# Forward pass of a retention, latent attention and gated delta network

A Trainium2 kernel in Tile, and a series of changes to it. Each change is traced through the code, then its result is given.

`dense` is the common loop: it loads a group of weight blocks, splits them into high and low F32R parts, runs three matmuls per 128-row block into a PSUM tile for each half of the tokens, and hands that tile to a callback. Two first-layer blocks are followed by `second_block`, which runs an `ffn`, the `mixer` and a second `ffn`. In `mixer` the `mla` generator does the latent attention over four head pairs and `gdn` the delta recurrence, while gates and partial outputs pass through DRAM tiles such as `g_dram`, `z_dram` and `ya_dram`. ScalarE evaluates Tanh, Exp and copies, VectorE and GpSimd do the elementwise work, and the sync queue issues the DMAs. Tile generates the semaphores from the recorded accesses, and tiles of one tag take its slots in written order.

## The inputs

The reference program's inputs, by name, type and shape:

~~~text
x: float32 [1, 512, 1024]
meta: float32 [16, 1024]
pre_norm_g: float32 [2, 1024]
w_in: float32 [2, 1024, 12288]
b_in: float32 [2, 12288]
conv_w: float32 [2, 3, 1024]
conv_b: float32 [2, 1024]
w_conv_out: float32 [2, 1024, 1024]
ret_gn_g: float32 [2, 2048]
w_ret_out: float32 [2, 2048, 1024]
w_o: float32 [2, 1024, 1024]
post_norm_g: float32 [2, 1024]
meta_tokens_2: float32 [16, 1024]
ffn1_norm_2: float32 [1, 1024]
ffn1_w_gate_2: float32 [1, 1024, 2816]
ffn1_w_up_2: float32 [1, 1024, 2816]
ffn1_w_down_2: float32 [1, 2816, 1024]
mix_norm_2: float32 [1, 1024]
w_in_2: float32 [1, 1024, 4528]
q_norm_2: float32 [1, 256]
w_uq_2: float32 [1, 256, 768]
kv_norm_2: float32 [1, 128]
w_ukv_2: float32 [1, 128, 1024]
w_mla_o_2: float32 [1, 512, 1024]
conv_w_2: float32 [1, 4, 1536]
a_log_2: float32 [1, 8]
dt_bias_2: float32 [1, 8]
gdn_norm_2: float32 [1, 64]
w_gdn_o_2: float32 [1, 512, 1024]
w_out_2: float32 [1, 1024, 1024]
ffn2_norm_2: float32 [1, 1024]
ffn2_w_gate_2: float32 [1, 1024, 2816]
ffn2_w_up_2: float32 [1, 1024, 2816]
ffn2_w_down_2: float32 [1, 2816, 1024]
final_norm_2: float32 [1024]
~~~

## The kernel

This version passes the check below. Parts that the changes do not touch are left out, as marked.

~~~python
import math
from contextlib import ExitStack
import numpy as np
import concourse.bass as bass
import concourse.tile as tile
from concourse import mybir
F32 = mybir.dt.float32
F32R = mybir.dt.float32r
I32 = mybir.dt.int32
AF = mybir.ActivationFunctionType
ALU = mybir.AluOpType
P = 128
D = 1024
KD = D // P
NM = 16
SEQ = 512
T = NM + SEQ
FULL = ((0, 272), (272, 256))
LATE = ((16, 256), (272, 256))
DEPTH = 2
NRH = 4
NB1 = 96
EPS = 1e-6
GN_EPS = 1e-5
MAGIC = 0x5F3759DF
C_PRE, C_BIN, C_CW, C_CB, C_GN, C_POST = 0, 8, 104, 128, 136, 152
C_L = 160
E_F1, E_MIX, E_F2, E_FIN, E_QN, E_KVN, E_CW, E_GN, E_ALOG, E_DT = 0, 8, 16, 24, 32, 34, 35, 83, 84, 85
E_N = 86
A_ROW = 96
B_ROW = 64
class Ctx:
    pass
def f32(ap):
    return ap.bitcast(F32)
def split(nc, hi, lo, src, scale=None):
    if scale is None:
        nc.scalar.activation(hi, src, AF.Copy)
        nc.vector.tensor_tensor(lo, src, f32(hi), ALU.subtract)
    else:
        nc.scalar.activation(hi, src, AF.Copy, scale=scale)
        nc.vector.scalar_tensor_tensor(lo, src, scale, f32(hi), ALU.mult, ALU.subtract)
def rsqrt(g, out, t, v, iters=3):
    nc = g.nc
    nc.vector.tensor_scalar(t.bitcast(I32), v.bitcast(I32), 1, None, ALU.logical_shift_right)
    nc.vector.tensor_scalar(out.bitcast(I32), t.bitcast(I32), -1, MAGIC, ALU.mult, ALU.add)
    for _ in range(iters):
        nc.vector.scalar_tensor_tensor(t, out, -0.5, out, ALU.mult, ALU.mult)
        nc.vector.tensor_tensor(t, t, v, ALU.mult)
        nc.vector.scalar_tensor_tensor(out, t, 1.5, out, ALU.add, ALU.mult)
def load_block(g, src, kt, slot):
    nc = g.nc
    hp, lp, rp, n = slot
    raw = rp.tile([P, KD, P], F32, tag="wraw", name="wraw")
    nc.sync.dma_start(raw[:, :kt, :], src)
    hi = hp.tile([P, KD, P], F32R, tag="whi", name="whi", bufs=n)
    lo = lp.tile([P, KD, P], F32R, tag="wlo", name="wlo", bufs=n)
    split(nc, hi[:, :kt, :], lo[:, :kt, :], raw[:, :kt, :])
    return hi, lo
def dense(g, jobs, halves, group, slots):
    nc = g.nc
    i = 0
    sizes = group if isinstance(group, (list, tuple)) else None
    gi = 0
    while i < len(jobs):
        n = sizes[min(gi, len(sizes) - 1)] if sizes else group
        gi += 1
        part = jobs[i : i + n]
        i += n
        w = [load_block(g, j[0], j[1], slots[k % len(slots)]) for k, j in enumerate(part)]
        for h in range(len(halves)):
            for job, (hi, lo) in zip(part, w):
                src, kt, x, consume = job[:4]
                t0, tn = (job[4] if len(job) > 4 else halves)[h]
                ps = g.ps.tile([P, 512], F32, tag="mm", name="mm", bufs=g.mm_bufs)
                o = ps[:, :tn]
                for k in range(kt):
                    xh, xl = x[k]
                    xs = slice(t0, t0 + tn)
                    nc.tensor.matmul(o, hi[:, k, :], xl[:, xs], start=k == 0, stop=False)
                    nc.tensor.matmul(o, hi[:, k, :], xh[:, xs], start=False, stop=False)
                    nc.tensor.matmul(o, lo[:, k, :], xh[:, xs], start=False, stop=k == kt - 1)
                consume(h, t0, tn, o)
def norm_rstd(g, pool, sacc, tn, dim, eps):
    nc = g.nc
    ps = g.ps.tile([P, 512], F32, tag="ax", name="ax", bufs=g.ax_bufs)
    nc.tensor.matmul(ps[:, :tn], g.ones, sacc, start=True, stop=True)
    v = pool.tile([P, 272], F32, tag="nv", name="nv")
    y = pool.tile([P, 272], F32, tag="ny", name="ny")
    t = pool.tile([P, 272], F32, tag="nsq", name="nt", bufs=2)
    nc.vector.tensor_scalar(v[:, :tn], ps[:, :tn], 1.0 / dim, eps, ALU.mult, ALU.add)
    rsqrt(g, y[:, :tn], t[:, :tn], v[:, :tn])
    return y[:, :tn]
def sum_squares(g, pool, srcs, tn, eng=None):
    nc = g.nc
    acc = pool.tile([P, 272], F32, tag="nacc", name="nacc")
    for k, s in enumerate(srcs):
        if k == 0:
            nc.scalar.activation(acc[:, :tn], s, AF.Square)
        else:
            sq = pool.tile([P, 272], F32, tag="nsq", name="nsq", bufs=2)
            nc.scalar.activation(sq[:, :tn], s, AF.Square)
            (eng or nc.vector).tensor_tensor(acc[:, :tn], acc[:, :tn], sq[:, :tn], ALU.add)
    return acc[:, :tn]
def norm_half(g, pool, h, gcols, x, t0, tn, dim=D):
    nc = g.nc
    s = slice(t0, t0 + tn)
    acc = sum_squares(g, pool, [t[:, s] for t in h], tn)
    r = norm_rstd(g, pool, acc, tn, dim, EPS)
    for k, t in enumerate(h):
        xn = pool.tile([P, 272], F32, tag="tc", name="nxn", bufs=2)
        nc.vector.scalar_tensor_tensor(xn[:, :tn], t[:, s], gcols[:, k : k + 1], r, ALU.mult, ALU.mult)
        split(nc, x[k][0][:, s], x[k][1][:, s], xn[:, :tn])
def norm_split(g, pool, h, gcols, x, halves, dim=D):
    for t0, tn in halves:
        norm_half(g, pool, h, gcols, x, t0, tn, dim)
def pair(g, pool, name, k=KD):
    return [
        (
            pool.tile([P, T], F32R, tag=f"{name}h{i}", name=f"{name}h{i}"),
            pool.tile([P, T], F32R, tag=f"{name}l{i}", name=f"{name}l{i}"),
        )
        for i in range(k)
    ]
def conv_phase(g, l, pool, x, apool, halves_out):
# ... lines 126 to 131 left out
    tp = lambda nm, b=2: pool.tile([P, 272], F32, tag=nm, name=nm, bufs=b)
    def cc(i):
        def f(h, t0, tn, ps):
            t = tp("ta")
            nc.scalar.activation(t[:, :tn], ps, AF.Identity, bias=col(C_BIN + 16 + i))
            st["cc", i, h] = t
        return f
    def ch(i):
        def f(h, t0, tn, ps):
            if h == 0:
                u = st["u", i] = pool.tile([P, T + 2], F32, tag="u", name="u", bufs=2)
# ... lines 143 to 156 left out
    def cb(i):
        def f(h, t0, tn, ps):
            y = st["y", i, h]
            nc.vector.scalar_tensor_tensor(y, ps, col(C_BIN + 8 + i), y, ALU.add, ALU.mult)
        return f
    def cz(i):
        def f(h, t0, tn, ps):
            y = st.pop(("y", i, h))
            z, t = tp("tc")[:, :tn], tp("ct")[:, :tn]
            nc.scalar.activation(z, ps, AF.Identity, bias=hcol(24 + i), scale=0.5)
            nc.scalar.activation(t, ps, AF.Tanh, bias=hcol(24 + i), scale=0.5)
            nc.vector.scalar_tensor_tensor(t, t, 1.0, z, ALU.add, ALU.mult)
            nc.gpsimd.tensor_tensor(y, y, t, ALU.mult)
            s = slice(t0, t0 + tn)
            split(nc, yc[i][0][:, s], yc[i][1][:, s], y)
        return f
# ... lines 173 to 182 left out
def gate_job(g, l, b, x, pool, st, key):
    nc = g.nc
    def f(h, t0, tn, ps):
        t = pool.tile([P, 272], F32, tag="ta", name="gt", bufs=2)
        nc.scalar.activation(t[:, :tn], ps, AF.Tanh, bias=g.hb[:, l * NB1 + b : l * NB1 + b + 1], scale=0.5)
        st[key, h] = t
    return (g.w_in[l, b], KD, x, f)
def first_layer(g, l, x, xpool, apool, front, halves, next_norm):
# ... lines 191 to 199 left out
    def conv_out(m):
        def f(h, t0, tn, ps):
            t = gst.pop((m, h))
            y = front.pool.tile([P, 272], F32, tag="tb", name="ya", bufs=2)[:, :tn]
            nc.vector.scalar_tensor_tensor(y, t[:, :tn], 1.0, ps, ALU.add, ALU.mult)
            nc.sync.dma_start(g.ya_dram[m][:, t0 : t0 + tn], y)
        return f
# ... lines 207 to 211 left out
    with ExitStack() as ctx:
        pool = ctx.enter_context(g.tc.tile_pool(name="ret", bufs=1))
        cos = pool.tile([P, T], F32, name="cos")
        sin = pool.tile([P, T], F32, name="sin")
# ... lines 216 to 218 left out
        for hd in range(NRH):
# ... lines 220 to 222 left out
            if hd == 1:
                def first(m):
                    def f(h, t0, tn, ps):
                        nc.scalar.activation(g.yb[m][:, t0 : t0 + tn], ps, AF.Copy)
                    return f
# ... lines 228 to 231 left out
    pool = back.pool = back.stack.enter_context(g.tc.tile_pool(name="back", bufs=1))
# ... lines 233 to 235 left out
    back.h = [pool.tile([P, T], F32, tag=f"h{k}", name=f"h{k}") for k in range(KD)]
    tb = [pool.tile([P, T], F32, tag=f"ty{m}", name=f"tb{m}") for m in range(KD)]
    for k in range(KD):
        nc.sync.dma_start(back.h[k], g.h_src[k])
    def gb(m):
        def f(h, t0, tn, ps):
            nc.scalar.activation(tb[m][:, t0 : t0 + tn], ps, AF.Tanh, bias=hcol(88 + m), scale=0.5)
        return f
# ... lines 244 to 246 left out
    def second(m):
        def f(h, t0, tn, ps):
            s = slice(t0, t0 + tn)
            ya = pool.tile([P, 272], F32, tag="ta", name="yar", bufs=2)[:, :tn]
            nc.sync.dma_start(ya, g.ya_dram[m][:, s])
            t = pool.tile([P, 272], F32, tag="tb", name="yt", bufs=2)[:, :tn]
            nc.vector.tensor_tensor(t, ps, g.yb[m][:, s], ALU.add)
            nc.vector.scalar_tensor_tensor(t, tb[m][:, s], 1.0, t, ALU.add, ALU.mult)
            nc.gpsimd.tensor_tensor(t, t, ya, ALU.add)
            split(nc, y[m][0][:, s], y[m][1][:, s], t)
        return f
    dense(g, [(g.w_ret_out[l, m, 1], KD, og, second(m)) for m in range(KD)], halves, 2, back.slots)
    y2 = [pool.tile([P, T], F32, tag=f"ty{m}", name=f"y2{m}") for m in range(KD)]
    accs = {}
    def wo(m):
        def f(h, t0, tn, ps):
            s = slice(t0, t0 + tn)
            nc.scalar.activation(y2[m][:, s], ps, AF.Copy, scale=0.5)
            if m == 0:
                a = accs[h] = pool.tile([P, 272], F32, tag="pacc", name="pacc", bufs=2)[:, :tn]
                nc.scalar.activation(a, ps, AF.Square, scale=0.5)
            else:
                q = pool.tile([P, 272], F32, tag="nsq", name="nsq", bufs=2)[:, :tn]
                nc.scalar.activation(q, ps, AF.Square, scale=0.5)
                nc.vector.tensor_tensor(accs[h], accs[h], q, ALU.add)
            if m == KD - 1:
                r = norm_rstd(g, pool, accs[h], tn, D, EPS)
                for k in range(KD):
                    q = pool.tile([P, 272], F32, tag="tb", name="yt", bufs=2)[:, :tn]
# ... lines 276 to 281 left out
def retention_head(g, l, hd, x, og, pool, cos, sin, halves):
# ... lines 283 to 286 left out
    tp = lambda nm, b=1: pool.tile([P, 272], F32, tag=nm, name=nm, bufs=b)
    q = pair(g, pool, "q", 2)
    k = pair(g, pool, "k", 2)
    dtab = pool.tile([P, P + T], F32, tag="dtab", name="dtab")
# ... lines 291 to 312 left out
    vf = [pool.tile([P, T], F32, tag=f"o{f}", name=f"v{f}") for f in range(4)]
    def vv(f):
        def fn(h, t0, tn, ps):
            nc.scalar.activation(vf[f][:, t0 : t0 + tn], ps, AF.Identity, bias=col(C_BIN + 48 + 4 * hd + f))
        return fn
# ... lines 318 to 320 left out
    for t, (m0, mn) in enumerate(starts):
        ps = g.ps.tile([P, 512], F32, tag="ax", name="ax", bufs=g.ax_bufs)
        for f in range(4):
            nc.tensor.transpose(ps[:mn, f * P : (f + 1) * P], vf[f][:, m0 : m0 + mn], g.ident)
        raw = pool.tile([P, 512], F32, tag="vraw", name="vraw")
        sm = pool.tile([P, 1], F32, tag="vsum", name="vsum", bufs=2)
        nc.scalar.activation(raw[:mn], ps[:mn], AF.Copy, accum_out=sm[:mn])
        mu = pool.tile([P, 1], F32, tag="vmu", name="vmu", bufs=2)
        nc.vector.tensor_scalar(mu[:mn], sm[:mn], -1.0 / 512, None, ALU.mult)
        vh = pool.tile([P, 512], F32R, tag=f"vh{t}", name=f"vh{t}")
        vl = pool.tile([P, 512], F32R, tag=f"vl{t}", name=f"vl{t}")
# ... lines 332 to 334 left out
    ov = [pool.tile([P, T], F32, tag=f"o{f}", name=f"o{f}") for f in range(4)]
    for h, (n0, nn) in enumerate(halves):
        tiles = []
        for t in range(3 if h == 0 else 5):
# ... lines 339 to 342 left out
            ps = g.ps.tile([P, 512], F32, tag="ax", name="ax", bufs=g.ax_bufs)
# ... lines 344 to 352 left out
            sh = pool.tile([P, 272], F32R, tag=f"sh{t}", name=f"sh{t}")[:mn, :cn]
            sl = pool.tile([P, 272], F32R, tag=f"sl{t}", name=f"sl{t}")[:mn, :cn]
# ... lines 355 to 357 left out
        for f in range(4):
            fs = slice(f * P, (f + 1) * P)
            ps = g.ps.tile([P, 512], F32, tag="pv", name="pv", bufs=g.pv_bufs)
# ... lines 361 to 378 left out
    def zz(f):
        def fn(h, t0, tn, ps):
            s = slice(t0, t0 + tn)
            b = 64 + 4 * hd + f
            z, t = tp("zz", 7)[:, :tn], tp("zt", 2)[:, :tn]
            nc.scalar.activation(z, ps, AF.Identity, bias=hcol(b), scale=0.5)
            nc.scalar.activation(t, ps, AF.Tanh, bias=hcol(b), scale=0.5)
            nc.vector.scalar_tensor_tensor(z, t, 1.0, z, ALU.add, ALU.mult)
            nc.gpsimd.tensor_tensor(z, z, ov[f][:, s], ALU.mult)
            split(nc, og[f][0][:, s], og[f][1][:, s], z)
        return fn
    dense(g, [(w(64 + 4 * hd + f), KD, x, zz(f)) for f in range(4)], halves, 2, g.slots)
def ffn(g, pool, slots, hs, x, names, a, halves, acts, done):
    nc = g.nc
    wg, wu, wd = (a[n] for n in names)
    nf = wg.shape[0]
    for c0 in range(0, nf, KD):
        kt = min(KD, nf - c0)
        act = acts()
        st = {}
        def gate(f):
            def fn(h, t0, tn, ps):
                z = pool.tile([P, 272], F32, tag="ta", name="fz", bufs=2)[:, :tn]
                t = pool.tile([P, 272], F32, tag="tb", name="ft", bufs=2)[:, :tn]
                nc.scalar.activation(t, ps, AF.Tanh, scale=0.5)
                nc.vector.scalar_tensor_tensor(z, t, 1.0, ps, ALU.add, ALU.mult)
                st[f, h] = z
            return fn
        def up(f):
            def fn(h, t0, tn, ps):
                z = st.pop((f, h))
                s = slice(t0, t0 + tn)
                nc.vector.tensor_tensor(z, ps, z, ALU.mult)
                split(nc, act[f][0][:, s], act[f][1][:, s], z)
            return fn
        jobs = []
        for f in range(kt):
            jobs += [(wg[c0 + f], KD, x, gate(f)), (wu[c0 + f], KD, x, up(f))]
        dense(g, jobs, halves, [6, 2, 4] if c0 == 0 else 2, slots)
        last = c0 + kt == nf
        def down(m):
            def fn(h, t0, tn, ps):
                s = slice(t0, t0 + tn)
                nc.vector.scalar_tensor_tensor(hs[m][:, s], ps, 0.25, hs[m][:, s], ALU.mult, ALU.add)
                if last and m == KD - 1:
                    done(h, t0, tn)
            return fn
        dense(g, [(wd[m][:, c0 : c0 + kt], kt, act, down(m)) for m in range(KD)], halves, [1, 7] if last else 2, slots)
def tok(t):
    return (0, NM) if t == 0 else (NM + P * (t - 1), P)
def gdn_inputs(g, mp, pool, x, a):
# ... lines 430 to 433 left out
    rows = pool.tile([P, T], F32, tag="uqr", name="rows")
    nc.gpsimd.memset(rows, 0.0)
    krot = pool.tile([32, T], F32, tag="osb", name="krot")
    g.krh = pool.tile([32, T], F32R, tag="uqh", name="krh")
    g.krl = pool.tile([32, T], F32R, tag="uql", name="krl")
    cmask = pool.tile([P, T], F32, tag="u", name="cmask", bufs=2)
# ... lines 440 to 442 left out
    na = pool.tile([P, 1], F32, name="na")
    nc.scalar.activation(na[ra], col(E_ALOG, A_ROW, A_ROW + 8), AF.Exp)
    nc.vector.tensor_scalar(na[ra], na[ra], -1.0, None, ALU.mult)
    gl = pool.tile([P, T], F32, tag="u", name="glog", bufs=2)
    def misc(h, t0, tn, ps):
        s = slice(t0, t0 + tn)
        r = pool.tile([32, 272], F32, tag="nv", name="kr")[:, :tn]
# ... lines 450 to 455 left out
        v = pool.tile([P, 272], F32, tag="ta", name="av", bufs=2)[ra, :tn]
        e = pool.tile([P, 272], F32, tag="tb", name="ae", bufs=2)[ra, :tn]
# ... lines 458 to 463 left out
        if t0 + tn == T:
# ... lines 465 to 477 left out
            tr = g.ps.tile([P, 512], F32, tag="ax", name="trr", bufs=g.ax_bufs)
            tr0 = g.ps.tile([P, 512], F32, tag="ax", name="trr0", bufs=g.ax_bufs)
# ... lines 480 to 490 left out
    def conv(i, dst):
        def fn(h, t0, tn, ps):
            if h == 0:
                u = st[i] = pool.tile([P, T + 3], F32, tag="u", name="u", bufs=2)
                nc.vector.memset(u[:, 0:3], 0.0)
            u = st[i]
            nc.scalar.activation(u[:, 3 + t0 : 3 + t0 + tn], ps, AF.Copy)
            y = pool.tile([P, 272], F32, tag="ta", name="cy", bufs=2)[:, :tn]
            t = pool.tile([P, 272], F32, tag="tb", name="ct", bufs=2)[:, :tn]
            nc.scalar.activation(y, u[:, t0 : t0 + tn], AF.Copy, scale=col(E_CW + i))
            for j in (1, 2, 3):
                nc.vector.scalar_tensor_tensor(
                    y, u[:, t0 + j : t0 + j + tn], col(E_CW + 12 * j + i), y, ALU.mult, ALU.add
                )
            nc.scalar.activation(t, y, AF.Tanh, scale=0.5)
            nc.vector.scalar_tensor_tensor(dst[:, t0 : t0 + tn], t, 1.0, y, ALU.add, ALU.mult)
# ... lines 507 to 514 left out
def gdn_norms(g, pool):
    nc = g.nc
    rqk = pool.tile([16, T], F32, tag="osb", name="rqk")
    for t0, tn in FULL:
        s = slice(t0, t0 + tn)
        ps = g.ps.tile([P, 512], F32, tag="ax", name="ss", bufs=g.ax_bufs)
        for j in range(8):
            sq = pool.tile([P, 272], F32, tag="ta", name="sqk", bufs=2)[:, :tn]
            nc.scalar.activation(sq, g.kq[j % 4][:, 1 - j // 4, s], AF.Square)
            nc.tensor.matmul(ps[:16, :tn], g.sel[:, j, :], sq, start=j == 0, stop=j == 7)
        v = pool.tile([P, 272], F32, tag="tb", name="nv", bufs=2)[:16, :tn]
        t = pool.tile([P, 272], F32, tag="ta", name="nt", bufs=2)[:16, :tn]
        nc.vector.tensor_scalar(v, ps[:16, :tn], 0.25, EPS, ALU.mult, ALU.add)
        rsqrt(g, rqk[:, s], t, v)
        nc.vector.tensor_scalar(rqk[:, s], rqk[:, s], g.rsc[:16], None, ALU.mult)
    nc.sync.dma_start(g.rows_dram[24:40], rqk)
    for p in range(4):
        for j in range(2):
            b = pool.tile([P, T], F32, tag="u", name="bc", bufs=2)
            for hh in range(2):
                nc.sync.dma_start(
                    b[64 * hh : 64 * hh + 64], g.rows_dram[24 + 8 * (1 - j) + 2 * p + hh].partition_broadcast(64)
                )
            nc.vector.tensor_tensor(g.kq[p][:, j, :], g.kq[p][:, j, :], b[:, :T], ALU.mult)
def mla(g, pool, x, a):
    nc = g.nc
    scale = 96.0 ** -0.5
    cq = [pool.tile([P, T], F32, tag=n, name="cq", bufs=b) for n, b in (("ph", 2), ("pl", 2), ("lsum", 1))]
    def keep(i):
        def fn(h, t0, tn, ps):
            nc.scalar.activation(cq[i][:, t0 : t0 + tn], ps, AF.Copy)
        return fn
# ... lines 547 to 553 left out
    for n, d in (("w_ukn", g.w_ukn), ("w_ukv", g.w_ukv)):
        raw = pool.tile([P, T], F32, tag="pt", name="ukr", bufs=2)[:, :512]
        nc.sync.dma_start(raw, d)
        hi = pool.tile([P, 512], F32R, tag=n + "h", name=n + "h")
        lo = pool.tile([P, 512], F32R, tag=n + "l", name=n + "l")
# ... lines 559 to 562 left out
    K, Q = [], []
    for j in range(2):
        z0, r0 = (96, 64) if j == 0 else (32, 0)
        kh, kl, qh, ql = (pool.tile([P, T], F32R, name=f"{n}{j}") for n in ("kh", "kl", "qh", "ql"))
# ... lines 567 to 571 left out
        K.append((kh, kl))
        Q.append((qh, ql))
    def mm3(o, l, r):
        (lh, ll), (rh, rl) = l, r
        nc.tensor.matmul(o, lh, rl, start=True, stop=False)
        nc.tensor.matmul(o, lh, rh, start=False, stop=False)
        nc.tensor.matmul(o, ll, rh, start=False, stop=True)
    ax = lambda: g.ps.tile([P, 512], F32, tag="ax", name="max", bufs=g.ax_bufs)
    for hp in range(4):
        vt = []
        for t in range(5):
            m0, mn = tok(t)
            ms = slice(0, P) if t == 0 else slice(m0, m0 + P)
            ps = ax()
            c = slice(min(P * hp, 256), min(P * hp, 256) + 256)
            v0 = P * hp - c.start
            mm3(ps[:, :256], (ch[:, ms], cl[:, ms]), (vvh[:, c], vvl[:, c]))
            vh = pool.tile([P, 3, 64], F32R, tag=f"vh{t}", name=f"vh{t}", bufs=g.vbufs)
            vl = pool.tile([P, 3, 64], F32R, tag=f"vl{t}", name=f"vl{t}", bufs=g.vbufs)
            nc.gpsimd.memset(f32(vh[:mn, 1, :]), 1.0)
            nc.gpsimd.memset(f32(vl[:mn, 1, :]), 0.0)
            src = ps[:mn, v0 : v0 + P].rearrange("p (b c) -> p b c", b=2)
            nc.scalar.activation(vh[:mn, 0:3:2, :], src, AF.Copy)
            nc.vector.tensor_tensor(vl[:mn, 0:3:2, :], src, f32(vh[:mn, 0:3:2, :]), ALU.subtract)
            vt.append((vh.rearrange("p b c -> p (b c)"), vl.rearrange("p b c -> p (b c)")))
        c = slice(P * hp, P * hp + P)
        for t0, tn in FULL:
            ps = ax()
            s = slice(t0, t0 + tn)
# ... lines 601 to 604 left out
        raw = pool.tile([P, 2, 2, P], F32, tag="uqr", name="uqr")
        nc.sync.dma_start(raw, g.w_uq[2 * hp : 2 * hp + 2].rearrange("h p k m -> p h k m"))
        uh = pool.tile([P, 2, 2, P], F32R, tag="uqh", name="uqh")
        ul = pool.tile([P, 2, 2, P], F32R, tag="uql", name="uql")
        split(nc, uh, ul, raw)
        for j in range(2):
            qh, ql = Q[j]
            r0, n0 = (64, 0) if j == 0 else (0, 64)
            n, r, w = slice(n0, n0 + 64), slice(r0, r0 + 32), slice(r0 + 32, r0 + 64)
            if hp:
                z0 = 96 if j == 0 else 32
                nc.gpsimd.memset(f32(qh[z0 : z0 + 1]), 0.0)
            for t0, tn in LATE:
# ... lines 618 to 620 left out
                for k in range(2):
# ... lines 622 to 624 left out
                    nc.tensor.matmul(o, ul[:, j, k], xh[:, s], start=False, stop=k == 1)
                split(nc, qh[n, s], ql[n, s], o[n])
                e = pool.tile([P, 272], F32, tag="nsq", name="qe", bufs=2)[:, :tn]
                b = pool.tile([P, 272], F32, tag="nv", name="qb")[:, :tn]
                nc.scalar.activation(e[r0 : r0 + 64], o[r0 : r0 + 64], AF.Copy)
                nc.gpsimd.tensor_tensor(b[r], e[w], g.ksin[w, s], ALU.mult)
                nc.gpsimd.tensor_tensor(e[r], e[r], g.kcos[r, s], ALU.mult)
                nc.gpsimd.tensor_tensor(e[r], e[r], b[r], ALU.add)
                nc.scalar.activation(qh[r, s], e[r], AF.Copy)
                nc.gpsimd.tensor_tensor(ql[r, s], e[r], f32(qh[r, s]), ALU.subtract)
        lsum = pool.tile([P, T], F32, tag="lsum", name="lsum")[:, :SEQ]
        osb = pool.tile([P, SEQ], F32, tag="osb", name="osb")
        for j in range(2):
            (kh, kl), (qh, ql) = K[j], Q[j]
            z0 = 96 if j == 0 else 32
            mps = g.ps.tile([P, 512], F32, tag="pv", name="mps", bufs=g.pv_bufs)
            for t in range(1, 5):
# ... lines 642 to 644 left out
                mx = pool.tile([P, 3], F32, tag="mx", name="mx", bufs=2)
                parts = [(0, nk)] if nk <= 512 else [(0, 272), (272, nk - 272)]
                for i, (c0, cn) in enumerate(parts):
                    ps = ax()
                    pn = max(cn, 256)
                    o = ps[:, :pn]
                    ks = slice(c0, c0 + pn)
                    last = c0 + cn == nk
                    nc.tensor.matmul(o, qh[:, qs], kl[:, ks], start=True, stop=False)
                    nc.tensor.matmul(o, qh[:, qs], kh[:, ks], start=False, stop=False)
                    nc.tensor.matmul(o, ql[:, qs], kh[:, ks], start=False, stop=not last)
                    if last:
# ... lines 657 to 666 left out
            pv = g.ps.tile([P, 512], F32, tag="pv", name="pv", bufs=g.pv_bufs)
            for t in range(5):
# ... lines 669 to 681 left out
                pt = pool.tile([P, T], F32, tag="pt", name="pt", bufs=2)[:mn, :cn]
                nc.scalar.activation(pt, o[:mn], AF.Exp, scale=scale)
                ph = pool.tile([P, T], F32R, tag="ph", name="ph", bufs=2)[:mn, :cn]
                pl = pool.tile([P, T], F32R, tag="pl", name="pl", bufs=2)[:mn, :cn]
# ... lines 686 to 698 left out
def gdn(g, pool, a):
    nc = g.nc
    qt = [pool.tile([P, T], F32, tag=f"qt{p}", name=f"qt{p}") for p in range(4)]
    egl = pool.tile([P, 4, 9], F32, name="egl")
# ... lines 703 to 708 left out
    lop = [pool.tile([P, 4, P], F32, name=f"lop{i}") for i in range(2)]
    sbd = [[pool.tile([P, 2, P], F32, name=f"sbd{gi}_{i}") for i in range(3)] for gi in range(2)]
    dt0 = pool.tile([NM, 8, NM], F32, name="dt0")
    lb = pool.tile([P, 32, 32], F32, tag="D0", name="lb")
    xb = pool.tile([P, 32, 32], F32, tag="D1", name="xb")
    bb = pool.tile([P, 32], F32, name="bb")
    lb0 = pool.tile([8, NM, NM], F32, name="lb0")
    xb0 = pool.tile([8, NM, NM], F32, name="xb0")
    bb0 = pool.tile([8, NM], F32, name="bb0")
# ... lines 718 to 724 left out
    ax = lambda: g.ps.tile([P, 512], F32, tag="ax", name="gax", bufs=g.ax_bufs)
    ta = lambda nm: pool.tile([P, 4, P], F32, tag="A", name=nm, bufs=4)
    tb = lambda nm: pool.tile([P, 4, P], F32, tag="B", name=nm, bufs=4)
    at = {}
    lo = [pool.tile([P, 8, 32], F32, name=f"lo{t}") for t in range(4)]
    for t in range(5):
        m0, mn = tok(t)
        s = slice(m0, m0 + mn)
        for gi in range(2):
# ... lines 734 to 740 left out
            A = at[t, gi] = pool.tile([P, 4, P], F32, name=f"at{t}_{gi}") if t else None
# ... lines 742 to 768 left out
    for L, X, B, n, N, dram in ((lb0, xb0, bb0, 8, NM, xb0_dram), (lb, xb, bb, P, 32, xb_dram)):
        nc.vector.tensor_tensor(L, L, B.unsqueeze(1).to_broadcast([n, N, N]), ALU.mult)
        tmp = pool.tile([P, 256], F32, tag="xt", name="xt")
# ... lines 772 to 780 left out
    dtp = [pool.tile([P, 8, P], F32, tag=f"D{i}", name=f"dtp{i}") for i in range(2)]
    for z in dtp:
        nc.gpsimd.memset(z, 0.0)
    S = [None, None]
    for t in range(5):
        m0, mn = tok(t)
        s = slice(m0, m0 + mn)
        if t:
            D = dtp[t % 2]
# ... lines 790 to 794 left out
        for gi in range(2):
# ... lines 796 to 801 left out
            R = ta("R").rearrange("p h (k d) -> p h k d", k=2)[:mn]
            kd = pool.tile([P, 4, 64], F32, tag="kd", name="kd", bufs=4)[:mn]
# ... lines 804 to 806 left out
            Z = tb("Z").rearrange("p h (k d) -> p (h k d)", k=2).rearrange("p (k h d) -> p k h d", k=2, h=4)[:mn]
# ... lines 808 to 817 left out
            else:
                X = tb("X")
# ... lines 820 to 822 left out
                Y = ta("Y")
# ... lines 824 to 833 left out
                wt = pool.tile([P, 2, P], F32, tag="wt", name="wt", bufs=4)
# ... lines 835 to 840 left out
            vn = pool.tile([P, 4, 64], F32, tag="vn", name="vn", bufs=4)[:mn]
            st.append((Z, wt, kd, vn))
        for ci in range(1 if t == 0 else 2):
# ... lines 844 to 847 left out
            for gi in range(2):
# ... lines 849 to 852 left out
                else:
                    ps = g.ps.tile([P, 512], F32, tag="pv", name="ws", bufs=g.pv_bufs)
# ... lines 855 to 859 left out
                if ch < 8:
                    ps = g.ps.tile([P, 512], F32, tag="pv", name="su", bufs=g.pv_bufs)
# ... lines 862 to 897 left out
def mixer(g, x, a):
    nc = g.nc
    w = lambda b: g.w_in_2[b]
    H2 = ((0, 256), (256, 256))
    with ExitStack() as ctx:
        mp = ctx.enter_context(g.tc.tile_pool(name="mix", bufs=1))
        g.kq = [mp.tile([P, 2, T], F32, tag=f"kq{p}", name=f"kq{p}") for p in range(4)]
        g.vf = [mp.tile([P, T], F32, tag=f"vf{p}", name=f"vf{p}") for p in range(4)]
        g.tcol = mp.tile([P, 5, P], F32, name="tcol")
        g.tbe = mp.tile([P, 5, 8], F32, name="tbe")
        g.thb = mp.tile([P, 5, 8], F32, name="thb")
        g.sel = mp.tile([P, 8, 16], F32, name="sel")
        nc.sync.dma_start(g.sel, a["sel"])
        g.rsc = mp.tile([16, 1], F32, name="rsc")
        nc.sync.dma_start(g.rsc, a["rsc"])
        om = mp.tile([P, 2, 4, SEQ], F32R, name="om")
        g.om = [(om[:, 0, i], om[:, 1, i]) for i in range(4)]
        with ExitStack() as c1:
            pool = c1.enter_context(g.tc.tile_pool(name="mla", bufs=1))
            for n, shape in (("kcos", [P, T]), ("ksin", [P, T])):
                t = pool.tile(shape, F32, name=n)
                nc.sync.dma_start(t, a[n])
                setattr(g, n, t)
            for n, src, m in (("mask", "cau", 384), ("maskt", "caut", 384)):
                raw = pool.tile([P, T], F32, tag="pt", name="mraw", bufs=2)[:, :m]
                nc.sync.dma_start(raw, a[src])
                t = pool.tile([P, m], F32R, name=n)
                nc.scalar.activation(t, raw, AF.Copy)
                setattr(g, n, t)
            g.idr = pool.tile([P, P], F32R, name="idr")
            nc.scalar.activation(g.idr, g.ident, AF.Copy)
            gj = gdn_inputs(g, mp, pool, x, a)
            gen = mla(g, pool, x, a)
            dense(g, next(gen) + gj[:1], FULL, 2, g.slots)
            dense(g, gj[1:], FULL, 2, g.slots)
            gdn_norms(g, pool)
            for _ in gen:
                pass
            def gg(m):
                def fn(h, t0, tn, ps):
                    t = pool.tile([P, 272], F32, tag="ta", name="gt", bufs=2)[:, :tn]
                    nc.scalar.activation(t, ps, AF.Tanh, scale=0.5)
                    nc.sync.dma_start(g.g_dram[m][:, t0 - NM : t0 - NM + tn], t)
                return fn
            dense(g, [(w(28 + m), KD, x, gg(m)) for m in range(KD)], LATE, 2, g.slots)
        mp2 = ctx.enter_context(g.tc.tile_pool(name="mix2", bufs=1))
        g.oT = mp2.tile([P, 4, SEQ], F32, name="oT")
        with ExitStack() as c2:
            pool = c2.enter_context(g.tc.tile_pool(name="gdn", bufs=1))
            g.gmask = pool.tile([P, P], F32, name="gmask")
            nc.sync.dma_start(g.gmask, a["gmask"])
            gdn(g, pool, a)
            def gz(p):
                def fn(h, t0, tn, ps):
                    t = pool.tile([P, 256], F32, tag="gt", name="zt", bufs=2)
                    nc.scalar.activation(t, ps, AF.Tanh, scale=0.5)
                    nc.vector.scalar_tensor_tensor(t, t, 1.0, ps, ALU.add, ALU.mult)
                    nc.sync.dma_start(g.z_dram[p][:, t0 - NM : t0 - NM + tn], t)
                return fn
            st = {}
            def gm(m):
                def fn(h, t0, tn, ps):
                    t = pool.tile([P, 256], F32, tag="gt", name="gt", bufs=2)
                    nc.scalar.activation(t, ps, AF.Tanh, scale=0.5)
                    st[m, h] = t
                return fn
            def mo(m):
                def fn(h, t0, tn, ps):
                    t = st.pop((m, h))
                    nc.vector.scalar_tensor_tensor(t, t, 1.0, ps, ALU.add, ALU.mult)
                    nc.sync.dma_start(g.ya_dram[m][:, NM + t0 : NM + t0 + tn], t)
                return fn
            jobs = []
            for m in range(KD):
                jobs += [(w(20 + m), KD, x, gm(m), LATE), (g.w_mla_o[m], 4, g.om, mo(m), H2)]
            jobs += [(w(16 + p), KD, x, gz(p)) for p in range(4)]
            dense(g, jobs, LATE, 2, g.slots)
        with ExitStack() as c3:
            pool = c3.enter_context(g.tc.tile_pool(name="gout", bufs=1))
            rr = pool.tile([8, SEQ], F32, name="rr")
            og = []
            for p in range(4):
                t = mp.tile([P, 2, SEQ], F32R, tag=f"kq{p}", name=f"og{p}")
                og.append((t[:, 0], t[:, 1]))
            zs = [pool.tile([P, SEQ], F32, tag=f"zs{p}", name=f"zs{p}") for p in range(4)]
            for p in range(4):
                nc.sync.dma_start(zs[p], g.z_dram[p])
            for t0, tn in H2:
                s = slice(t0, t0 + tn)
                ps = g.ps.tile([P, 512], F32, tag="ax", name="so", bufs=g.ax_bufs)
                for p in range(4):
                    sq = pool.tile([P, 256], F32, tag="nsq", name="sqo", bufs=2)
                    nc.scalar.activation(sq, g.oT[:, p, s], AF.Square)
                    nc.tensor.matmul(ps[:8, :tn], g.sel[:, p, 0:8], sq, start=p == 0, stop=p == 3)
                v = pool.tile([P, 256], F32, tag="nv", name="nv")[:8]
                t = pool.tile([P, 256], F32, tag="nsq", name="nt", bufs=2)[:8]
# ... lines 994 to 997 left out
                for p in range(4):
                    b = pool.tile([P, 256], F32, tag="bo", name="bo", bufs=4)
# ... lines 1000 to 1004 left out
            def go(m):
                def fn(h, t0, tn, ps):
                    s = slice(NM + t0, NM + t0 + tn)
                    t = pool.tile([P, 256], F32, tag="ta", name="tg", bufs=2)
                    r = pool.tile([P, 256], F32, tag="ra", name="mr", bufs=2)
                    nc.sync.dma_start(t, g.g_dram[m][:, t0 : t0 + tn])
                    nc.sync.dma_start(r, g.ya_dram[m][:, s])
                    nc.vector.scalar_tensor_tensor(t, t, 1.0, ps, ALU.add, ALU.mult)
                    nc.gpsimd.tensor_tensor(t, t, r, ALU.add)
                    split(nc, y[m][0][:, s], y[m][1][:, s], t)
                return fn
            y = pair(g, g.xp, "p")
            dense(g, [(g.w_gdn_o[m], 4, og, go(m)) for m in range(KD)], H2, 2, g.slots)
    return y
def second_block(g, a, out, x, xpool, apool, front, first, dbg, upto):
    nc = g.nc
    hs = front.h
    nx = {}
    def mix_norm(h, t0, tn):
        if h == 0:
            nx["x"] = pair(g, xpool, "p")
        norm_half(g, front.pool, hs, g.cols2[:, E_MIX:], nx["x"], t0, tn)
    if "dbg_h" in a:
        for k in range(KD):
            nc.sync.dma_start(hs[k], a["dbg_h"][k])
        for h, (t0, tn) in enumerate(FULL):
            mix_norm(h, t0, tn)
    else:
        ffn(g, front.pool, front.slots, hs, x, ("f1g", "f1u", "f1d"), a, FULL, lambda: pair(g, apool, "p"), mix_norm)
    if dbg is not None and "ffn1" in dbg:
        for k in range(KD):
            nc.sync.dma_start(dbg["ffn1"][k], hs[k])
    x = nx["x"]
    for k in range(KD):
        nc.sync.dma_start(g.h_dram[k], hs[k])
    front.close()
    first.close()
    if upto == "ffn1":
        return
    assert xpool is g.xp
    with ExitStack() as ctx:
        y = mixer(g, x, a)
        g.yp = ctx.enter_context(g.tc.tile_pool(name="yp", bufs=1))
        pool = ctx.enter_context(g.tc.tile_pool(name="back2", bufs=1))
        slots = [g.slots[0]] * 3 + [(pool, pool, g.raw, 4)] * 4
        hs = [pool.tile([P, T], F32, tag=f"h{k}", name=f"h{k}") for k in range(KD)]
        for k in range(KD):
            nc.sync.dma_start(hs[k], g.h_dram[k])
        x = pair(g, g.yp, "p")
        def out_proj(m):
            def fn(h, t0, tn, ps):
                s = slice(t0, t0 + tn)
                nc.vector.scalar_tensor_tensor(hs[m][:, s], ps, 0.5, hs[m][:, s], ALU.mult, ALU.add)
                if m == KD - 1:
                    norm_half(g, pool, hs, g.cols2[:, E_F2:], x, t0, tn)
            return fn
        dense(g, [(g.w_out[m], KD, y, out_proj(m)) for m in range(KD)], LATE, [1, 7], slots)
        if dbg is not None and "mix" in dbg:
            for k in range(KD):
                nc.sync.dma_start(dbg["mix"][k], hs[k])
        if upto == "mix":
            return
        def final(h, t0, tn):
            s = slice(t0, t0 + tn)
            acc = sum_squares(g, pool, [t[:, s] for t in hs], tn)
            r = norm_rstd(g, pool, acc, tn, D, EPS)
            for k in range(KD):
                q = pool.tile([P, 272], F32, tag="tb", name="fo", bufs=2)[:, :tn]
                nc.vector.scalar_tensor_tensor(q, hs[k][:, s], g.cols2[:, E_FIN + k : E_FIN + k + 1], r, ALU.mult, ALU.mult)
                nc.sync.dma_start(out[k][:, t0 - NM : t0 - NM + tn], q)
        ffn(g, pool, slots, hs, x, ("f2g", "f2u", "f2d"), a, LATE, lambda: pair(g, g.xp, "p"), final)
        if dbg is not None and "ffn2" in dbg:
            for k in range(KD):
                nc.sync.dma_start(dbg["ffn2"][k], hs[k])
def program(tc, a, out, dbg=None, upto=None):
# ... lines 1080 to 1085 left out
    with ExitStack() as ctx:
        g.ps = ctx.enter_context(tc.tile_pool(name="ps", bufs=1, space=bass.MemoryType.PSUM))
        dram = ctx.enter_context(tc.tile_pool(name="dram", bufs=1, space=bass.MemoryType.DRAM))
        g.ya_dram = [dram.tile([P, T], F32, name=f"yad{m}") for m in range(KD)]
        g.h_dram = [dram.tile([P, T], F32, name=f"hd{m}") for m in range(KD)]
        g.rows_dram = dram.tile([48, T], F32, name="rowsd")
        g.blk_dram = [
            dram.tile(sh, F32, name=f"blk{i}") for i, sh in enumerate(([8, NM, NM], [P, 32, 32], [8, NM, NM], [P, 32, 32]))
        ]
        g.z_dram = [dram.tile([P, SEQ], F32, name=f"zd{m}") for m in range(4)]
        g.g_dram = [dram.tile([P, SEQ], F32, name=f"gd{m}") for m in range(KD)]
        const = ctx.enter_context(tc.tile_pool(name="const", bufs=1))
        g.ones = const.tile([P, P], F32, name="ones")
        nc.vector.memset(g.ones, 1.0)
        g.ident = const.tile([P, P], F32, name="ident")
        nc.sync.dma_start(g.ident, a["ident"])
        g.cols = const.tile([P, DEPTH * C_L], F32, name="cols")
        nc.sync.dma_start(g.cols, a["cols"])
        g.cols2 = const.tile([P, E_N], F32, name="cols2")
        nc.sync.dma_start(g.cols2, a["cols2"])
        g.hb = const.tile([P, DEPTH * NB1], F32, name="hb")
# ... lines 1107 to 1109 left out
        g.xp = ctx.enter_context(tc.tile_pool(name="xp", bufs=1))
        g.raw = ctx.enter_context(tc.tile_pool(name="raw", bufs=3))
        wp = ctx.enter_context(tc.tile_pool(name="wp", bufs=3))
        g.slots = [(wp, wp, g.raw, 3)]
        first = ExitStack()
        g.act = first.enter_context(tc.tile_pool(name="act", bufs=1))
        ybp = first.enter_context(tc.tile_pool(name="yb", bufs=1))
        g.yb = [ybp.tile([P, T], F32, name=f"yb{m}") for m in range(KD)]
        front = Ctx()
        front.stack = ExitStack()
        front.close = front.stack.close
        pool = front.pool = front.stack.enter_context(tc.tile_pool(name="front", bufs=1))
        front.slots = [g.slots[0]] * 3 + [(pool, pool, g.raw, 4)] * 4
        front.group = 7
        hs = [pool.tile([P, T], F32, tag=f"h{k}", name=f"h{k}") for k in range(KD)]
        for t0, tn in FULL:
            for k in range(KD):
                nc.sync.dma_start(hs[k][:, t0 : t0 + tn], a["h"][k][:, t0 : t0 + tn])
        g.h_src = [a["h"][k] for k in range(KD)]
        x = pair(g, g.xp, "p")
        norm_split(g, front.pool, hs, g.cols[:, C_PRE:], x, FULL)
        xpool, apool = g.xp, g.act
        if "dbg_h" in a:
            front.h = hs
            return second_block(g, a, out, x, xpool, apool, front, first, dbg, upto)
        for l in range(DEPTH):
            nx = {}
            def next_norm(back, h):
                if h == 0:
                    nx["x"] = pair(g, apool, "p")
                if l + 1 < DEPTH:
                    cols, hv = g.cols[:, (l + 1) * C_L + C_PRE :], FULL
                else:
                    cols, hv = g.cols2[:, E_F1:], FULL
                    if h == 0:
                        for k in range(KD):
                            nc.sync.dma_start(back.h[k][:, 0:NM], a["meta2"][k])
                norm_half(g, back.pool, back.h, cols, nx["x"], *hv[h])
            front = first_layer(g, l, x, xpool, apool, front, FULL if l == 0 else LATE, next_norm)
            x = nx["x"]
            xpool, apool = apool, xpool
            if l + 1 < DEPTH:
                for k in range(KD):
                    nc.sync.dma_start(g.h_dram[k], front.h[k])
                g.h_src = g.h_dram
            if dbg is not None and f"L{l}" in dbg:
                for k in range(KD):
                    nc.sync.dma_start(dbg[f"L{l}"][k], front.h[k])
            if upto == f"L{l}":
                front.close()
                first.close()
                return
        second_block(g, a, out, x, xpool, apool, front, first, dbg, upto)
def blocks(w, kt=None):
    *lead, k, m = w.shape
    n = len(lead)
    v = w.reshape(*lead, k // P, P, m // P, P)
    return np.ascontiguousarray(v.transpose(*range(n), n + 2, n + 1, n, n + 3))
def colvec(v):
    return v.reshape(-1, P).T
def layout(i):
# ... lines 1171 to 1207 left out
    c2 += [np.tile(i["gdn_norm_2"][0], 2)[:, None]]
# ... lines 1209 to 1215 left out
def constants():
# ... lines 1217 to 1231 left out
    c["kcos"] = np.tile(np.concatenate([cs, cs]), (4, 1)).astype(np.float32)
    c["ksin"] = np.tile(np.concatenate([-sn, sn]), (4, 1)).astype(np.float32)
# ... lines 1234 to 1238 left out
    c["eye32"] = np.tile(np.eye(32, dtype=np.float32), (P, 1, 1))
# ... lines 1240 to 1246 left out
def kernel(**inputs):
# ... lines 1248 to 1253 left out
    for n, v in host.items():
        arrays[f"in_{n}_dram"] = v
        aps[n] = nc.dram_tensor(f"in_{n}_dram", v.shape, mybir.dt.from_np(v.dtype), kind="ExternalInput").ap()
    out = nc.dram_tensor("out_0_dram", (KD, P, SEQ), F32, kind="ExternalOutput").ap()
# ... lines 1258 to 1263 left out
~~~

## The check

Each version is built for the chip and then run in the instruction-level simulator with its race detector on. The run must end, and the outputs must be finite and agree with the reference within bounds. A version can fail by a data race (a PSUM bank conflict among them), a semaphore race, a deadlock, NaN or inf, wrong values, a read of memory that it has not written, or a refusal by the build. The simulator fills memory that was never written with NaN and refuses most reads of bytes that still belong to an earlier tile. Tile gives a tile its slot at its first write; tiles of one tag take their slots in the order in which the code first writes them, while other ready work may be reordered; a deadlock over slots is found when the kernel is built.

## Change 1, to the kernel above

This one passes the check and is taken as given; a later change starts from it.

~~~diff
--- before.py
+++ after.py
@@ -1024,13 +1024,7 @@
         if h == 0:
             nx["x"] = pair(g, xpool, "p")
         norm_half(g, front.pool, hs, g.cols2[:, E_MIX:], nx["x"], t0, tn)
-    if "dbg_h" in a:
-        for k in range(KD):
-            nc.sync.dma_start(hs[k], a["dbg_h"][k])
-        for h, (t0, tn) in enumerate(FULL):
-            mix_norm(h, t0, tn)
-    else:
-        ffn(g, front.pool, front.slots, hs, x, ("f1g", "f1u", "f1d"), a, FULL, lambda: pair(g, apool, "p"), mix_norm)
+    ffn(g, front.pool, front.slots, hs, x, ("f1g", "f1u", "f1d"), a, FULL, lambda: pair(g, apool, "p"), mix_norm)
     if dbg is not None and "ffn1" in dbg:
         for k in range(KD):
             nc.sync.dma_start(dbg["ffn1"][k], hs[k])
~~~

## Change 2, on top of change 1

~~~diff
--- before.py
+++ after.py
@@ -929,17 +929,10 @@
             gj = gdn_inputs(g, mp, pool, x, a)
             gen = mla(g, pool, x, a)
             dense(g, next(gen) + gj[:1], FULL, 2, g.slots)
+            for _ in gen:
+                pass
             dense(g, gj[1:], FULL, 2, g.slots)
             gdn_norms(g, pool)
-            for _ in gen:
-                pass
-            def gg(m):
-                def fn(h, t0, tn, ps):
-                    t = pool.tile([P, 272], F32, tag="ta", name="gt", bufs=2)[:, :tn]
-                    nc.scalar.activation(t, ps, AF.Tanh, scale=0.5)
-                    nc.sync.dma_start(g.g_dram[m][:, t0 - NM : t0 - NM + tn], t)
-                return fn
-            dense(g, [(w(28 + m), KD, x, gg(m)) for m in range(KD)], LATE, 2, g.slots)
         mp2 = ctx.enter_context(g.tc.tile_pool(name="mix2", bufs=1))
         g.oT = mp2.tile([P, 4, SEQ], F32, name="oT")
         with ExitStack() as c2:
@@ -953,6 +946,12 @@
                     nc.scalar.activation(t, ps, AF.Tanh, scale=0.5)
                     nc.vector.scalar_tensor_tensor(t, t, 1.0, ps, ALU.add, ALU.mult)
                     nc.sync.dma_start(g.z_dram[p][:, t0 - NM : t0 - NM + tn], t)
+                return fn
+            def gg(m):
+                def fn(h, t0, tn, ps):
+                    t = pool.tile([P, 256], F32, tag="gt", name="gt", bufs=2)
+                    nc.scalar.activation(t, ps, AF.Tanh, scale=0.5)
+                    nc.sync.dma_start(g.g_dram[m][:, t0 - NM : t0 - NM + tn], t)
                 return fn
             st = {}
             def gm(m):
@@ -970,7 +969,7 @@
             jobs = []
             for m in range(KD):
                 jobs += [(w(20 + m), KD, x, gm(m), LATE), (g.w_mla_o[m], 4, g.om, mo(m), H2)]
-            jobs += [(w(16 + p), KD, x, gz(p)) for p in range(4)]
+            jobs += [(w(16 + p), KD, x, gz(p)) for p in range(4)] + [(w(28 + m), KD, x, gg(m)) for m in range(KD)]
             dense(g, jobs, LATE, 2, g.slots)
         with ExitStack() as c3:
             pool = c3.enter_context(g.tc.tile_pool(name="gout", bufs=1))
@@ -1123,9 +1122,6 @@
         x = pair(g, g.xp, "p")
         norm_split(g, front.pool, hs, g.cols[:, C_PRE:], x, FULL)
         xpool, apool = g.xp, g.act
-        if "dbg_h" in a:
-            front.h = hs
-            return second_block(g, a, out, x, xpool, apool, front, first, dbg, upto)
         for l in range(DEPTH):
             nx = {}
             def next_norm(back, h):
~~~

The change finishes the `mla` generator before `gj[1:]` and `gdn_norms`, moves the `gg` jobs into the later `gdn` pool's `dense`, and drops the `dbg_h` return. Two things are to be checked: whether tiles sharing `uqr`, `uqh`, `uql`, `osb` and `u` are last read before their slots are refilled, and whether every `g_dram[m]` is fully written before `go` loads it.

The one-slot tags now see this order: `rows` and four `raw` on `uqr`; `krh` and four `uh` on `uqh`; `krl` and four `ul` on `uql`; `krot`, four `osb` and `rqk` on `osb`. `gj[:1]` with the first jobs of `mla` and then the rest of the generator are traced first. The body of `conv`, traced later, works on `u`, `y`, `t` and `dst`. The `osb` tiles are locals of `mla`, which has finished, and `rqk` is written and stored inside `gdn_norms`. Each predecessor's accesses thus precede its successor's first write. Tag `u` has two slots: a `dense` group of 2 opens two tiles and finishes both at `h == 1`, and each `b` is read once, into `g.kq`.

`gg` now supplies eight jobs over `LATE`, where `t0 - NM` is 0 and 256 and `tn` is 256. The 16 stores cover all 512 columns of every `g_dram[m]`. Each `gt` tile of `gg` is stored in the callback that makes it, after every `gm` tile has been popped. `go` is traced later, in `c3`, and loads the same halves, so Tile makes each load wait for its store. `go` is also the first to write `y` over the slots of `x`, after the `gg` matmuls.

Verdict: it passes the check.

Result: the version passed the check.

## Change 3, to the kernel above

~~~diff
--- before.py
+++ after.py
@@ -954,6 +954,12 @@
                     nc.vector.scalar_tensor_tensor(t, t, 1.0, ps, ALU.add, ALU.mult)
                     nc.sync.dma_start(g.z_dram[p][:, t0 - NM : t0 - NM + tn], t)
                 return fn
+            def gg(m):
+                def fn(h, t0, tn, ps):
+                    t = pool.tile([P, 256], F32, tag="gt", name="gt", bufs=2)
+                    nc.scalar.activation(t, ps, AF.Tanh, scale=0.5)
+                    nc.sync.dma_start(g.g_dram[m][:, t0 - NM : t0 - NM + tn], t)
+                return fn
             st = {}
             def gm(m):
                 def fn(h, t0, tn, ps):
@@ -970,7 +976,7 @@
             jobs = []
             for m in range(KD):
                 jobs += [(w(20 + m), KD, x, gm(m), LATE), (g.w_mla_o[m], 4, g.om, mo(m), H2)]
-            jobs += [(w(16 + p), KD, x, gz(p)) for p in range(4)]
+            jobs += [(w(16 + p), KD, x, gz(p)) for p in range(4)] + [(w(28 + m), KD, x, gg(m)) for m in range(KD)]
             dense(g, jobs, LATE, 2, g.slots)
         with ExitStack() as c3:
             pool = c3.enter_context(g.tc.tile_pool(name="gout", bufs=1))
~~~

The change adds a second `gg` and its eight jobs to the `dense` call in the `gdn` pool, leaving the earlier `gg` in the `mla` pool in place. Two things are to be checked: whether the two rounds of stores to `g_dram` and the loads in `go` are ordered, and whether the `gt` slots rotate among `gm`, `gz` and `gg` without a cyclic wait.

The first `gg` fills its `dense` call in `c1`: eight jobs by two halves, 16 stores at columns 0 and 256, each 256 wide. The second stores to the same ranges in `c2`, from the same `w(28 + m)`, `x` and Tanh, so the bytes are equal. `g_dram[m]` is a tile of the DRAM pool, so Tile records both rounds and the loads of `go`, traced last in `c3`. The Trainium skill's page "DMA: Bandwidth & Descriptors" says that the ordering a kernel author has between dependent DMAs is a wait on the completion semaphore, and Tile emits those waits. The first `gg` has run all its callbacks before `pool` is rebound.

Tag `gt` has two slots for 40 tiles: 16 from `gm`, 8 from `gz`, 16 from `gg`. A group of 2 is exactly one `gm` and its `mo`, so `st.pop((m, h))` empties the entry within the same half, and one tile is held. `gz` and `gg` store their tile in the callback that made it. Every tile's last access therefore precedes the write that needs its slot, and each wait points backwards.

Verdict: it passes the check.

Result: the version passed the check.

## Change 4, to the kernel above

~~~diff
--- before.py
+++ after.py
@@ -929,17 +929,10 @@
             gj = gdn_inputs(g, mp, pool, x, a)
             gen = mla(g, pool, x, a)
             dense(g, next(gen) + gj[:1], FULL, 2, g.slots)
+            for _ in gen:
+                pass
             dense(g, gj[1:], FULL, 2, g.slots)
             gdn_norms(g, pool)
-            for _ in gen:
-                pass
-            def gg(m):
-                def fn(h, t0, tn, ps):
-                    t = pool.tile([P, 272], F32, tag="ta", name="gt", bufs=2)[:, :tn]
-                    nc.scalar.activation(t, ps, AF.Tanh, scale=0.5)
-                    nc.sync.dma_start(g.g_dram[m][:, t0 - NM : t0 - NM + tn], t)
-                return fn
-            dense(g, [(w(28 + m), KD, x, gg(m)) for m in range(KD)], LATE, 2, g.slots)
         mp2 = ctx.enter_context(g.tc.tile_pool(name="mix2", bufs=1))
         g.oT = mp2.tile([P, 4, SEQ], F32, name="oT")
         with ExitStack() as c2:
~~~

The change finishes the `mla` generator before `gj[1:]` and `gdn_norms`, and deletes `gg` with its `dense` call from the `mla` pool. Two things are to be checked: whether tiles sharing `uqr`, `uqh`, `uql`, `osb` and `u` are last read before their slots are refilled in the new order, and whether every `g_dram[m]` that `go` loads has been written.

`gj[:1]` is traced with the first jobs of `mla`, then the generator runs to its end, then `gj[1:]` and `gdn_norms`. On `uqr`, `uqh` and `uql` the tiles of `gdn_inputs` stand before those of the `hp` loop. On `osb` the order is `krot`, four `osb`, `rqk`; `rqk` lives wholly inside `gdn_norms`, after the generator's locals are finished. Tag `u` has two slots, a group of 2 `conv` jobs ends both its tiles at `h == 1`, and each `b` is read once. The slots hold.

The deleted `gg` carried `nc.sync.dma_start(g.g_dram[m][:, t0 - NM : t0 - NM + tn], t)`, 16 stores that filled the eight `[P, SEQ]` tiles. With it gone, `g_dram` goes from its `dram.tile` allocation straight to `go`. There `nc.sync.dma_start(t, g.g_dram[m][:, t0 : t0 + tn])` for `m` 0 and `t0` 0 fetches 128 by 256 elements that were never written, and the simulator holds NaN in every one. A chip would not find the gate of `gg` in those bytes either, so the value multiplied into `ps` would be wrong there too.

Verdict: it produces NaN or inf.

Result: the version produced NaN or inf.

~~~text
NonfiniteError: gd0_85 has 32768 nan elements, 100%
~~~
